# A change to a kernel

A Trainium2 kernel in raw Bass. Each change is traced through the code before it is run; then its result is given, and at the end why.

## The inputs

From the reference program:

~~~python
D_MODEL = 2048
BATCH = 1
SEQ = 256
DEPTH = 1
N_HEADS = 16
QK_NOPE_DIM = 128
QK_ROPE_DIM = 64
QK_HEAD_DIM = QK_NOPE_DIM + QK_ROPE_DIM
V_HEAD_DIM = 128
Q_LORA_RANK = 512
KV_LORA_RANK = 512
ROPE_THETA = 10000.0
Q_BLOCK = 128
POOL_WINDOWS = (2, 4, 8, 16)
POOL_GROUPS = 4
POOL_GROUP_DIM = D_MODEL // 8
POOL_WIDTH = POOL_GROUPS * POOL_GROUP_DIM
N_BRANCHES = 2
D_FF = (8 * D_MODEL + 3 * 256 - 1) // (3 * 256) * 256
EPS = 1e-6
IN_SPLITS = (Q_LORA_RANK, KV_LORA_RANK, QK_ROPE_DIM, POOL_WIDTH, N_BRANCHES * D_MODEL)
D_IN = sum(IN_SPLITS)
CHUNK = 64
SB_HEADS = 8
SB_HEAD_DIM = 128
SB_WIDTH = SB_HEADS * SB_HEAD_DIM
SGU_GROUPS = 8
SGU_GROUP_DIM = 128
SGU_WIDTH = SGU_GROUPS * SGU_GROUP_DIM
SGU_LEN = 128
D_FF_2 = 4 * D_MODEL
IN_COLS = 3 * SB_WIDTH + 2 * SGU_WIDTH + 2 * D_MODEL
_drawn_inputs = setup_inputs
def setup_inputs(seed=0):
    out = dict(first_inputs(seed))
    for name, value in second_inputs(seed + 1).items():
        if name != "x":
            out[name + "_2"] = value
    return out
def setup_inputs(seed=0):
    import zlib
    import numpy as np
    out = dict(_drawn_inputs(seed))
    spreads = {}
    factors = {'attn_norm_g': 4.413,
     'b_gate': 8.0,
     'q_a_norm_g': 8.0,
     'kv_a_norm_g': 8.0,
     'q_norm_g': 8.0,
     'k_norm_g': 8.0,
     'pool_scale': 14.532,
     'ffn_norm_g': 12.816,
     'g_q_2': 200.0,
     'g_k_2': 200.0,
     'sgu_ln_g_2': 38.384,
     'sgu_ln_b_2': 200.0,
     'b_spatial_2': 31.616,
     'g_mix_2': 5.24,
     'g_ff_2': 8.0}
    for name, (base, spread) in spreads.items():
        noise = np.random.default_rng([zlib.crc32(name.encode()), seed]).standard_normal(out[name].shape)
        drawn = base * np.exp(spread * noise) if base else spread * noise
        out[name] = __import__('jax').numpy.asarray(drawn.astype(out[name].dtype))
    for name, factor in factors.items():
        out[name] = (out[name] * factor).astype(out[name].dtype)
    return out
~~~

## The kernel

This version passes the check below. Parts that the changes do not touch are left out, as marked.

~~~python
import numpy as np
import concourse.bass as bass
from concourse import mybir
F32 = mybir.dt.float32
F32R = mybir.dt.float32r
I32 = mybir.dt.int32
ALU = mybir.AluOpType
ACT = mybir.ActivationFunctionType
AX = mybir.AxisListType
P = 128
TOK = 2
S = TOK * P
D = 2048
KC = D // P
N = 512
EPS = 1e-6
Q_RANK, KV_RANK, ROPE, POOL = 512, 512, 64, 1024
NOPE, VDIM, HEADS = 128, 128, 16
QK = NOPE + ROPE
HALF = ROPE // 2
POOL_WINDOWS = (2, 4, 8, 16)
D_FF = 5632
COL_KV = Q_RANK
COL_KR = COL_KV + KV_RANK
COL_POOL = COL_KR + ROPE
COL_GATE = COL_POOL + POOL
PAIRS = HEADS // 2
SM_SCALE = QK ** -0.5
SB = 1024
SB_HEADS = 8
SGU = 1024
GROUPS = 8
CHUNK = 64
D_FF2 = 8192
COL_U = 3 * SB
COL_VS = COL_U + SGU
COL_GATE2 = COL_VS + SGU
SB_SCALE = 128 ** -0.5
RAW = 4
SPLIT = 4
LEAD = 4
LO_CREDIT = 2 * RAW
EVAC_CREDIT = 2
NB1 = D_FF // N
NB2 = D_FF2 // N
C_ID, C_CAUSAL, C_AFTER, C_ONES, C_PAST, C_FREQ = 0, 128, 512, 640, 768, 896
C_END = 928
TWO_PI = 2 * np.pi
PI_1 = 6.28125
PI_2 = float(np.float32(np.round((TWO_PI - PI_1) * 2 ** 21) / 2 ** 21))
PI_3 = float(TWO_PI - PI_1 - PI_2)
MAGIC = 1.5 * 2 ** 23
PI_MAX = 3.1415925
FULL = (KC, N)
SHORT = (4, N)
SUB = [FULL, (4, 2 * QK), SHORT]
PLAN = [
    ("in", 1, [FULL, FULL, (KC, ROPE), FULL, FULL]),
    ("pool", 2, [(8, N), (8, N)]),
    ("heads_first", 1, SUB),
    ("heads", (PAIRS - 2) // 2, SUB + SUB),
    ("heads_last", 1, SUB),
    ("attn_o", 1, [(KC - 4, N)] * 2 + [SHORT] * 2 + [FULL] * 2),
    ("out", 1, [FULL] * 4),
    ("ffn_first", 1, [FULL, FULL]),
    ("ffn", NB1 - 2, [FULL, FULL] + [SHORT] * 4),
    ("ffn_last", 1, [FULL, FULL] + [SHORT] * 8),
    ("in2", 1, [FULL] * 10),
    ("gates2", SB_HEADS // 2 - 1, [FULL] * 2),
    ("gates2_last", 1, [FULL] * 2),
    ("mix2", 4, [(8, N), (8, N)]),
    ("out2", 1, [FULL] * 4),
    ("ffn2_first", 1, [FULL]),
    ("ffn2", NB2 - 2, [FULL] + [SHORT] * 4),
    ("ffn2_last", 1, [FULL] + [SHORT] * 8),
]
class At:
    def __init__(self, name, i=0):
        gran = panel = 0
        for stage, turns, panels in PLAN:
            sizes = [k // 2 for k, _ in panels]
            if stage == name:
                break
            gran += turns * sum(sizes)
            panel += turns * len(panels)
        self.i, self.panels = i, panels
        self.gran0, self.panel0 = gran, panel
        self.starts = [sum(sizes[:p]) for p in range(len(sizes) + 1)]
        self.per = self.starts[-1]
        assert turns == 1 or self.per % (2 * RAW) == 0
    def gran(self, p, k=0):
        return self.i * self.per + (self.gran0 + self.starts[p] + k)
    def slot(self, p, k=0):
        return (self.gran0 + self.starts[p] + k) % SPLIT
    def raw_slot(self, p, k=0):
        return (self.gran0 + self.starts[p] + k) // 2 % RAW
    def loads(self, p, k=0):
        return self.i * (16 * self.per // (2 * RAW)) + 16 * ((self.gran0 + self.starts[p] + k) // (2 * RAW) + 1)
    def end(self, p):
        return self.gran(p, self.panels[p][0] // 2)
    def panel(self, p):
        return self.i * len(self.panels) + (self.panel0 + p)
    def pair(self, p):
        return (self.panel0 + p) % 2
def two_blocks(nc, x, positions, attn_norm_g, w_in, b_gate, q_a_norm_g, w_q_b, kv_a_norm_g, w_kv_b,
# ... lines 106 to 110 left out
    def place(name, shape, dtype=F32, offset=None):
        size = 4 * int(np.prod(shape[1:]))
        if offset is None:
            offset = at_byte[0]
            at_byte[0] += (size + 31) // 32 * 32
        return nc.alloc_sbuf_tensor_at(name, shape, dtype, offset=offset)
    xres = place("xres", [P, TOK, D])
    lhs_hi = place("lhs_hi", [P, KC, S], F32R)
    lhs_lo = place("lhs_lo", [P, KC, S], F32R)
    raw = place("raw", [P, RAW, 4, N])
    w_hi = place("w_hi", [P, SPLIT, 2, N], F32R)
    w_lo = place("w_lo", [P, SPLIT, 2, N], F32R)
    mix = place("mix", [P, TOK, 2 * D])
    act_t = place("act_t", [P, KC, S])
    low_at = at_byte[0]
    low_hi = place("low_hi", [P, 8, S], F32R)
    low_lo = place("low_lo", [P, 8, S], F32R)
    qk_t = place("qk_t", [P, 16, S], offset=low_at)
    con = place("con", [P, C_END])
    cols = place("cols", [P, 16])
    small = place("small", [P, 96])
    cosd = place("cosd", [P, TOK, ROPE])
    sind = place("sind", [P, TOK, ROPE])
    krr = place("krr", [P, TOK, ROPE])
    pos_i = place("pos_i", [P, TOK], I32)
    arena = place("arena", [P, 6144])
    assert at_byte[0] <= nc.sbuf_base + nc.sbuf_bytes_remaining, at_byte[0]
    def part(start, *shape):
        size = int(np.prod(shape))
        ap = arena[:, start:start + size]
        if len(shape) == 2:
            return ap.rearrange("p (a b) -> p a b", a=shape[0])
        if len(shape) == 3:
            return ap.rearrange("p (a b c) -> p a b c", a=shape[0], b=shape[1])
        return ap
    gain = part(0, D)
    pool_a = part(2048, 4, 384)
    gain_cq = part(3584, N)
    gain_ckv = part(4096, N)
    junk = part(4608, N)
    q_rows = part(0, TOK, 2, QK)
    k_rows = part(768, TOK, 2, QK)
    v_rows = part(1536, TOK, 2, VDIM)
    q_tn = part(2048, 2, S)
    k_tn = part(2560, 2, S)
    p_t = part(2048, 2, 384)
    q_tr = part(3072, 2, S)
    k_tr = part(3584, 2, S)
    gate_tmp = part(3072, TOK, N)
    probs = part(4096, 2, 384)
    squares = part(4096, TOK, 2, QK)
    rope_a = part(4096, TOK, 2, ROPE)
    rope_b = part(4352, TOK, 2, ROPE)
    gain_q = part(5120, QK)
    gain_k = part(5312, QK)
    bias = part(5504, N)
    act_f = part(2048, TOK, N)
    hid = part(3072, TOK, N)
    vs = part(0, TOK, SGU)
    us = part(2048, TOK, SGU)
    vb = part(4096, TOK, SB)
    z_neg = part(0, 384)
    z_pos = part(384, 384)
    z_abs = part(768, 384)
    att = part(1152, 384)
# ... lines 176 to 187 left out
    ident = con[:, C_ID:C_ID + P]
    causal = con[:, C_CAUSAL:C_CAUSAL + 384]
    after = con[:, C_AFTER:C_AFTER + P]
# ... lines 191 to 194 left out
    x_inv = small[:, 72:74]
    x_ss = small[:, 74:82].rearrange("p (t b) -> p t b", t=TOK)
    inv_x = small[:, 82:90]
    kr_ss, cq_ss, cq_inv = small[:, 16:18], small[:, 18:20], small[:, 20:22]
# ... lines 199 to 202 left out
    pairs = [nc.alloc_psum_tensor(f"pair{i}", [P, TOK, N], F32) for i in range(2)]
    aux = nc.alloc_psum_tensor("aux", [P, 4, N], F32)
    third = aux[:, 2:4, :]
    sem = nc.alloc_semaphore
    raw_loaded = [sem(f"raw_loaded{r}") for r in range(RAW)]
    hi_ready = sem("hi_ready")
    lo_ready = sem("lo_ready")
    gran_used = sem("gran_used")
    evac_done = sem("evac_done")
    ident_loaded = sem("ident_loaded")
    x_loaded = [sem(f"x_loaded{b}") for b in range(4)]
    x_inv_ready = sem("x_inv_ready")
    loaded = {n: sem("loaded_" + n) for n in (
        "con", "pos", "cols", "cq", "pool", "qk", "bias", "gain", "qk2", "ln")}
    side_go = sem("side_go")
    bias_used = sem("bias_used")
    sumsq = sem("sumsq")
    ms_ready = sem("ms_ready")
    rms_ready = sem("rms_ready")
    rows_ready = sem("rows_ready")
    turned = sem("turned")
    lhs_hi_ready = sem("lhs_hi_ready")
    lhs_ready = sem("lhs_ready")
    angles = sem("angles")
    sines = sem("sines")
    pool_mm = sem("pool_mm")
    pool_out = sem("pool_out")
    low_rows = sem("low_rows")
    low_turned = sem("low_turned")
    low_hi_ready = sem("low_hi_ready")
    low_ready = sem("low_ready")
    mix_ones = sem("mix_ones")
    kr_sq = sem("kr_sq")
    gate_in = sem("gate_in")
    gate_out = sem("gate_out")
    q_sq = sem("q_sq")
    kv_sq = sem("kv_sq")
    qk_done = sem("qk_done")
    qk_turned = sem("qk_turned")
    qk_copied = sem("qk_copied")
    scored = sem("scored")
    max_ready = sem("max_ready")
    exp_done = sem("exp_done")
    p_ready = sem("p_ready")
    p_turned = sem("p_turned")
    p_copied = sem("p_copied")
    av_done = sem("av_done")
    av_stored = sem("av_stored")
    act_ready = sem("act_ready")
    hid_ready = sem("hid_ready")
    hid_turned = sem("hid_turned")
    hid_hi_ready = sem("hid_hi_ready")
    hid_lo_ready = sem("hid_lo_ready")
    qk2_sq = sem("qk2_sq")
    qk2_ready = sem("qk2_ready")
    qk2_turned = sem("qk2_turned")
    qk2_copied = sem("qk2_copied")
    gelu_done = sem("gelu_done")
# ... lines 261 to 277 left out
    def token_rows(ap):
        return ap.rearrange("(t p) n -> p t n", p=P)
    block = nc.Block()
    with block:
        @block.sync
        def _(sp):
            def load(at, p, w, col, row0=0, groups=None):
                kch, n = at.panels[p]
                for g in range(kch // 4) if groups is None else groups:
                    k = 2 * g
                    sp.wait_ge(lo_ready, at.gran(p, k) + 2)
                    rows = w[bass.ds(row0 + g * 4 * P, 4 * P), bass.ds(col, n)]
                    sp.dma_start(raw[:, at.raw_slot(p, k), :, 0:n],
                                 rows.rearrange("(c p) n -> p c n", p=P)
                                 ).then_inc(raw_loaded[at.raw_slot(p, k)], 16)
            w1, w2 = w_in[0], w_in_2[0]
            at = At("in")
            sp.dma_start(ident, consts[:, C_ID:C_ID + P]).then_inc(ident_loaded, 16)
            for b in range(4):
                blk = slice(b * N, (b + 1) * N)
# ... lines 298 to 305 left out
            def sub(at, p, u):
                load(at, p, w1, u * N + COL_GATE)
                load(at, p + 1, w_q_b[0], u * (2 * QK))
                load(at, p + 2, w_kv_b[0], (u * P) * 4)
# ... lines 310 to 326 left out
            def ffn_block(at, i):
                load(at, 0, w_ffn_gate[0], i * N + N)
                load(at, 1, w_ffn_up[0], i * N + N)
                for j in range(4):
                    load(at, 2 + j, w_ffn_down[0], j * N, i * N)
# ... lines 332 to 352 left out
            def ffn2_block(at, i):
                load(at, 0, w_ff1_2[0], i * N + N)
                for j in range(4):
                    load(at, 1 + j, w_ff2_2[0], j * N, i * N)
# ... lines 357 to 368 left out
        def _(pool):
            def to_all(dst, row, what):
                pool.dma_start(dst, row.partition_broadcast(P)).then_inc(loaded[what], 16)
            pool.dma_start(con[:, P:C_END], consts[:, P:C_END]).then_inc(loaded["con"], 16)
            with nc.allow_non_contiguous_dma("a few columns"):
# ... lines 374 to 403 left out
        def _(act):
            def hi(at, p, k0, k1, after_panel=None):
                for k in range(k0, k1):
                    width = at.panels[p][1] if after_panel is None else after_panel
                    act.wait_ge(raw_loaded[at.raw_slot(p, k)], at.loads(p, k))
                    act.wait_ge(gran_used, at.gran(p, k) + 1)
                    h = (at.gran0 + at.starts[p] + k) % 2
                    nc.scalar.activation(w_hi[:, at.slot(p, k), :, 0:width],
                                         raw[:, at.raw_slot(p, k), 2 * h:2 * h + 2, 0:width],
                                         ACT.Copy).then_inc(hi_ready, 1)
            def panel_done(at, p):
                act.wait_ge(gran_used, at.end(p) + SPLIT)
            def root(n_before, dst, src):
                act.wait_ge(ms_ready, n_before + 1)
                nc.scalar.activation(dst, src, ACT.Sqrt).then_inc(rms_ready, 1)
            def squares_of(b, at=None, p=None):
                if at is not None:
                    act.wait_ge(evac_done, at.panel(p) + 1 + EVAC_CREDIT)
                for t in range(TOK):
                    nc.scalar.activation(mix[:, 1, 2 * D - N:2 * D], xres[:, t, b * N:(b + 1) * N],
                                         ACT.Square, accum_out=x_ss[:, t, b:b + 1])
                    act.drain()
                if b == 3:
                    act.sem_inc(sumsq, 1)
            def x_norm(n_roots):
                root(n_roots, x_inv, x_inv)
            def piece(r, p, free=None):
                act.wait_ge(turned, 8 * r + p + 1)
                if free is not None:
                    act.wait_ge(gran_used, free)
                kq, t = p // 2, p % 2
                nc.scalar.activation(lhs_hi[:, 4 * kq:4 * kq + 4, t * P:(t + 1) * P],
                                     aux[:, p % 4, :].rearrange("p (c t) -> p c t", c=4),
                                     ACT.Copy).then_inc(lhs_hi_ready, 1)
            def pieces(r, kq, free=None):
                piece(r, 2 * kq, free)
                piece(r, 2 * kq + 1, free)
            def refill(kq):
                nc.scalar.activation(lhs_hi[:, 4 * kq:4 * kq + 4, :], act_t[:, 4 * kq:4 * kq + 4, :],
                                     ACT.Copy).then_inc(lhs_hi_ready, 1)
            def bridge(r, at, p, nxt, between=None):
                for kq in range(3):
                    hi(at, p, 4 + 2 * kq, 6 + 2 * kq)
                    pieces(r, kq, at.gran(p, 2 * kq + 2) + SPLIT)
                hi(at, p, 10, 12)
                if between is not None:
                    between()
                hi(nxt, 0, 4, 6)
                pieces(r, 3, at.gran(p, 8) + SPLIT)
                hi(nxt, 0, 6, 8)
            act.sem_inc(gran_used, SPLIT)
            at = At("in")
            for b in range(4):
                pieces(0, b)
                hi(at, 0, 2 * b, 2 * b + 2)
                if b:
                    squares_of(b - 1)
            squares_of(3)
            hi(at, 1, 0, 2)
            x_norm(0)
            hi(at, 1, 2, 8)
            act.wait_ge(angles, 1)
            nc.scalar.activation(cosd[:, :, 0:HALF], cosd[:, :, HALF:ROPE], ACT.Sin)
            nc.scalar.activation(sind[:, :, HALF:ROPE], sind[:, :, 0:HALF], ACT.Sin)
            act.drain().then_inc(sines, 1)
            act.wait_ge(x_inv_ready, 1)
            def low_squares(p):
                panel_done(at, p)
                for t in range(TOK):
                    nc.scalar.activation(junk, pairs[at.pair(p)][:, t, :], ACT.Square,
                                         scale=x_inv[:, t:t + 1], accum_out=cq_ss[:, t:t + 1])
                    act.drain()
                act.sem_inc(sumsq, 1)
            for p in range(2, 5):
                hi(at, p, 0, 4)
                if p == 4:
                    low_squares(3)
                    root(1, cq_inv, cq_inv)
                if p == 3:
                    panel_done(at, 2)
                    for t in range(TOK):
                        nc.scalar.activation(junk[:, 0:ROPE], pairs[at.pair(2)][:, t, 0:ROPE], ACT.Square,
                                             scale=x_inv[:, t:t + 1], accum_out=kr_ss[:, t:t + 1])
                        act.drain()
                    act.sem_inc(kr_sq, 1)
                hi(at, p, 4, 8)
                if p == 4:
                    for b in range(4):
                        act.wait_ge(pool_mm, b + 1)
                        nc.scalar.activation(act_t[:, 2 * b:2 * b + 2, :],
                                             aux[:, b, :].rearrange("p (c t) -> p c t", c=2), ACT.Copy)
                    act.drain().then_inc(pool_out, 1)
            nxt = At("pool")
            hi(nxt, 0, 0, 4)
            for j in range(8):
                act.wait_ge(pool_mm, 4 + j // 2 + 1)
                act.wait_ge(loaded["cols"], 32)
                nc.scalar.activation(low_hi[:, j, :], aux[:, j // 2, (j % 2) * S:(j % 2 + 1) * S], ACT.Copy,
                                     scale=cols[:, j:j + 1]).then_inc(low_hi_ready, 1)
            low_squares(4)
            root(2, cq_inv, cq_inv)
            with act.Fori(0, 2) as i:
                at = At("pool", i)
                for p in range(2):
                    hi(at, p, 4, 8)
            def turned_low():
                for q in range(4):
                    act.wait_ge(low_turned, q + 1)
                    c0, t = 4 * (q // 2), q % 2
                    nc.scalar.activation(low_hi[:, c0:c0 + 4, t * P:(t + 1) * P],
                                         aux[:, q, :].rearrange("p (c t) -> p c t", c=4),
                                         ACT.Copy).then_inc(low_hi_ready, 1)
            def attend_a(u):
                root(u + 2, inv, inv)
            def attend_b(u):
                act.wait_ge(qk_turned, u)
                nc.scalar.activation(q_tn, aux[:, 0, :].rearrange("p (h t) -> p h t", h=2), ACT.Copy)
                nc.scalar.activation(k_tn, aux[:, 1, :].rearrange("p (h t) -> p h t", h=2), ACT.Copy)
                nc.scalar.activation(q_tr[0:ROPE], aux[0:ROPE, 2, :].rearrange("p (h t) -> p h t", h=2),
                                     ACT.Copy)
                nc.scalar.activation(k_tr[0:ROPE], aux[0:ROPE, 3, :].rearrange("p (h t) -> p h t", h=2),
                                     ACT.Copy)
                act.drain().then_inc(qk_copied, 1)
            def attend_c(u):
                act.wait_ge(max_ready, u)
                for h in range(2):
                    for t in range(TOK):
                        c = slice(0, P) if t == 0 else slice(P, 3 * P)
                        nc.scalar.activation(probs[:, h, c], probs[:, h, c], ACT.Exp,
                                             bias=row_max[:, 2 * t + h:2 * t + h + 1],
                                             accum_out=row_sum[:, 2 * t + h:2 * t + h + 1])
                act.drain().then_inc(exp_done, 1)
            def attend_d(u):
                act.wait_ge(p_turned, u)
                nc.scalar.activation(p_t, aux[:, 2:4, 0:384], ACT.Copy).then_inc(p_copied, 1)
            def attend_e(u):
                act.wait_ge(av_done, u)
                nc.scalar.activation(act_t[:, bass.ds(u * 2 - 2, 2), :],
                                     aux[:, 0, :].rearrange("p (h t) -> p h t", h=2), ACT.Copy
                                     ).then_inc(av_stored, 1)
            def rows_q(at, p, u):
                panel_done(at, p)
                nc.scalar.activation(squares, pairs[at.pair(p)][:, :, 0:2 * QK].rearrange(
                    "p t (h d) -> p t h d", h=2), ACT.Square).then_inc(q_sq, 1)
            def rows_kv(at, p, u):
                panel_done(at, p)
                kv = pairs[at.pair(p)][:].rearrange("p t (h d) -> p t h d", h=2)
                act.wait_ge(q_sq, u * 2 + 2)
                nc.scalar.activation(squares[:, :, :, 0:NOPE], kv[:, :, :, 0:NOPE], ACT.Square)
                nc.scalar.activation(v_rows, kv[:, :, :, NOPE:NOPE + VDIM], ACT.Copy)
                act.drain().then_inc(kv_sq, 1)
# ... lines 555 to 611 left out
            def hid_turn(b, c0=0):
                for t in range(TOK):
                    act.wait_ge(hid_turned, b * 2 + t + 1)
                    nc.scalar.activation(low_hi[:, c0:c0 + 4, t * P:(t + 1) * P],
                                         aux[:, t, :].rearrange("p (c t) -> p c t", c=4),
                                         ACT.Copy).then_inc(hid_hi_ready, 1)
            def gate_function(at, p, b, func, src):
                panel_done(at, p)
                act.wait_ge(hid_ready, b + 1)
                for t in range(TOK):
                    nc.scalar.activation(act_f[:, t, :], src[:, t, :], func, scale=x_inv[:, t:t + 1])
                act.drain().then_inc(act_ready, 1)
# ... lines 624 to 631 left out
            def block(at, i, last=False):
                hi(at, 0, 4, 8)
                hid_turn(i)
                hi(at, 1, 0, 4)
                gate_function(at, 0, i + 1, ACT.Sigmoid, pairs[at.pair(0)][:])
                hi(at, 1, 4, 8)
                for j in range(4):
                    hi(at, 2 + j, 0, 2)
                    if last and j == 2:
                        hid_turn(NB1 - 1, 4)
                hi(at, 5, 2, 6)
# ... lines 643 to 660 left out
            def values2(at, p):
                panel_done(at, p)
                for t in range(TOK):
                    nc.scalar.activation(vb[:, t, (p - 8) * N:(p - 7) * N], pairs[at.pair(p)][:, t, :],
                                         ACT.Copy, scale=x_inv[:, t:t + 1])
                act.drain().then_inc(gelu_done, 1)
            def next_key(head):
                nc.scalar.activation(k_head, qk_t[:, bass.ds(head + 8, 1), :].rearrange("p a t -> p (a t)"),
                                     ACT.Copy)
                act.drain().then_inc(keys_copied, 1)
# ... lines 671 to 673 left out
            for p in range(1, 10):
                panel_done(at, p - 1)
                src = pairs[at.pair(p - 1)]
                if p <= 4:
# ... lines 678 to 685 left out
                    for t in range(TOK):
                        act.wait_ge(qk2_turned, 2 * p + t - 1)
                        nc.scalar.activation(qk_t[:, 4 * p - 4:4 * p, t * P:(t + 1) * P],
                                             aux[:, t, :].rearrange("p (c t) -> p c t", c=4),
                                             ACT.Copy).then_inc(qk2_copied, 1)
                    hi(at, p, 10, 12)
                elif p <= 8:
# ... lines 693 to 715 left out
            def head2(at, p, head, last=False):
# ... lines 717 to 730 left out
                if last:
                    for kq in range(3):
                        act.wait_ge(gran_used, at.gran(p, 2 * kq + 2) + SPLIT)
                        refill(kq)
                        if kq:
# ... lines 736 to 770 left out
            def block2(at, i, last=False):
                hi(at, 0, 4, 8)
                hid_turn(i + NB1)
                hi(at, 1, 0, 4)
                gate_function(at, 0, i + (NB1 + 1), ACT.Relu, third)
                hi(at, 1, 4, 8)
                if last:
                    hid_turn(NB1 + NB2 - 1, 4)
                hi(at, 4, 2, 6)
# ... lines 780 to 785 left out
        def _(dve):
            v = nc.vector
            def lo(at, p, k0, k1, width=None):
                for k in range(k0, k1):
                    n = at.panels[p][1] if width is None else width
                    h = (at.gran0 + at.starts[p] + k) % 2
                    dve.wait_ge(hi_ready, at.gran(p, k) + 1)
                    v.tensor_tensor(w_lo[:, at.slot(p, k), :, 0:n],
                                    raw[:, at.raw_slot(p, k), 2 * h:2 * h + 2, 0:n],
                                    w_hi[:, at.slot(p, k), :, 0:n].bitcast(F32),
                                    ALU.subtract).then_inc(lo_ready, 1)
            def panel_done(at, p):
                dve.wait_ge(gran_used, at.end(p) + SPLIT)
            def inverse_root(n_roots, dst, src, count, between=None):
                v.tensor_scalar(dst, src, 1.0 / count, EPS, ALU.mult, ALU.add).then_inc(ms_ready, 1)
                if between is not None:
                    between()
                dve.wait_ge(rms_ready, n_roots + 1)
                v.reciprocal(dst, dst)
                dve.drain()
            def x_norm(n_sums, n_roots):
                dve.wait_ge(sumsq, n_sums + 1)
                v.tensor_reduce(ss[:, 0:2], x_ss, AX.X, ALU.add)
                dve.drain()
                inverse_root(n_roots, x_inv, ss[:, 0:2], D)
                dve.sem_inc(x_inv_ready, 1)
            def gained(b):
                c = slice(b * N, (b + 1) * N)
                v.tensor_tensor(mix[:, :, c], xres[:, :, c],
                                gain[:, c].unsqueeze(1).broadcast_to([P, TOK, N]), ALU.mult
                                ).then_inc(rows_ready, 2)
            def pieces(n_hi, kq):
                for p in (2 * kq, 2 * kq + 1):
                    dst = slice(p % 2 * P, (p % 2 + 1) * P)
                    dve.wait_ge(lhs_hi_ready, n_hi + p + 1)
                    v.tensor_tensor(lhs_lo[:, 4 * kq:4 * kq + 4, dst],
                                    aux[:, p % 4, :].rearrange("p (c t) -> p c t", c=4),
                                    lhs_hi[:, 4 * kq:4 * kq + 4, dst].bitcast(F32),
                                    ALU.subtract).then_inc(lhs_ready, 1)
            def refill(n_hi, kq):
                dve.wait_ge(lhs_hi_ready, n_hi + kq + 1)
                c = slice(4 * kq, 4 * kq + 4)
                v.tensor_tensor(lhs_lo[:, c, :], act_t[:, c, :], lhs_hi[:, c, :].bitcast(F32),
                                ALU.subtract).then_inc(lhs_ready, 2)
            def bridge(n_hi, at, p, nxt, last_rows, between=None):
# ... lines 831 to 842 left out
                lo(nxt, 0, 6, 8)
            def rope(dst, src, tmp_a, tmp_b, heads):
                def table(t):
                    return t if heads is None else t.unsqueeze(2).broadcast_to([P, TOK, heads, ROPE])
                def halves(ap):
                    if heads is None:
                        return ap[:, :, 0:HALF], ap[:, :, HALF:ROPE]
                    return ap[:, :, :, 0:HALF], ap[:, :, :, HALF:ROPE]
                c, s = table(cosd[:]), table(sind[:])
                v.tensor_tensor(tmp_a, src, c, ALU.mult)
                v.tensor_tensor(halves(tmp_b)[0], halves(src)[1], halves(s)[0], ALU.mult)
                v.tensor_tensor(halves(tmp_b)[1], halves(src)[0], halves(s)[1], ALU.mult)
                dve.drain()
                v.tensor_tensor(dst, tmp_a, tmp_b, ALU.add)
                dve.drain()
# ... lines 858 to 883 left out
            def rope_tables():
                dve.wait_ge(sines, 1)
                v.tensor_copy(cosd[:, :, HALF:ROPE], cosd[:, :, 0:HALF])
                v.tensor_scalar(sind[:, :, 0:HALF], sind[:, :, HALF:ROPE], -1.0, None, ALU.mult)
# ... lines 888 to 894 left out
                lo(at, 0, 2 * b, 2 * b + 2)
            lo(at, 1, 0, 2)
            x_norm(0, 0)
            lo(at, 1, 2, 4)
            def low_norm(p, n_sums, n_roots, gains, rows):
                dve.wait_ge(sumsq, n_sums + 1)
                inverse_root(n_roots, cq_inv, cq_ss, Q_RANK)
                v.tensor_tensor(cq_inv, cq_inv, x_inv, ALU.mult)
                dve.drain()
                for t in range(TOK):
                    ins = v.scalar_tensor_tensor(rows[:, t, :], pairs[at.pair(p)][:, t, :],
                                                 cq_inv[:, t:t + 1], gains, ALU.mult, ALU.mult)
                dve.drain().then_inc(evac_done, 1)
            for p in range(1, 5):
                if p > 1:
                    lo(at, p, 0, 4)
                panel_done(at, p - 1)
                if p <= 2:
                    for t in range(TOK):
                        v.tensor_scalar(u_rows[:, t, (p - 1) * N:p * N], pairs[at.pair(p - 1)][:, t, :],
                                        x_inv[:, t:t + 1], None, ALU.mult)
                    dve.drain().then_inc(evac_done, 1)
                if p == 2:
                    rope_tables()
                if p == 3:
                    dve.wait_ge(loaded["qk"], 32)
                    dve.wait_ge(kr_sq, 1)
                    for t in range(TOK):
                        v.scalar_tensor_tensor(krr[:, t, :], pairs[at.pair(2)][:, t, 0:ROPE],
                                               x_inv[:, t:t + 1], gain_k[:, NOPE:QK], ALU.mult, ALU.mult)
                    dve.drain().then_inc(evac_done, 1)
                    ta = junk[:, 128:256].rearrange("p (t f) -> p t f", t=TOK)
                    tb = junk[:, 256:384].rearrange("p (t f) -> p t f", t=TOK)
                    rope(krr[:], krr[:], ta, tb, None)
                if p == 4:
                    dve.wait_ge(loaded["cq"], 32)
                    low_norm(3, 1, 1, gain_cq, cq_rows)
                lo(at, p, 4, 8)
                if p == 1:
                    rope_angles()
            nxt = At("pool")
            lo(nxt, 0, 0, 4)
            for j in range(8):
                dve.wait_ge(low_hi_ready, j // 2 * 2 + 2)
                v.scalar_tensor_tensor(low_lo[:, j, :], aux[:, j // 2, (j % 2) * S:(j % 2 + 1) * S],
                                       cols[:, j:j + 1], low_hi[:, j, :].bitcast(F32),
                                       ALU.mult, ALU.subtract).then_inc(low_ready, 1)
            panel_done(at, 4)
            low_norm(4, 2, 2, gain_ckv, ckv_rows)
            dve.sem_inc(low_rows, 1)
            with dve.Fori(0, 2) as i:
                at = At("pool", i)
                for p in range(2):
                    lo(at, p, 4, 8)
                    panel_done(at, p)
                    v.tensor_copy(mix[:, :, bass.ds(i * (2 * N) + p * N, N)], pairs[at.pair(p)][:]
                                  ).then_inc(evac_done, 1)
            def turned_low():
                for q in range(4):
                    dve.wait_ge(low_hi_ready, 8 + q + 1)
                    c0, t = 4 * (q // 2), q % 2
                    v.tensor_tensor(low_lo[:, c0:c0 + 4, t * P:(t + 1) * P],
                                    aux[:, q, :].rearrange("p (c t) -> p c t", c=4),
                                    low_hi[:, c0:c0 + 4, t * P:(t + 1) * P].bitcast(F32),
                                    ALU.subtract).then_inc(low_ready, 1)
            def per_head(scales, first, n):
                return scales[:, first:first + 4].rearrange("p (t h) -> p t h", t=TOK).unsqueeze(3).broadcast_to(
                    [P, TOK, 2, n])
            def attend_a(u):
                v.tensor_tensor(ss[:, 4:8].rearrange("p (t h) -> p t h", t=TOK),
                                ss[:, 4:8].rearrange("p (t h) -> p t h", t=TOK),
                                kr_ss.unsqueeze(2).broadcast_to([P, TOK, 2]), ALU.add)
                dve.drain()
                inverse_root(u + 2, inv, ss, QK)
                v.tensor_tensor(q_rows, q_rows, per_head(inv, 0, QK), ALU.mult)
                v.tensor_tensor(k_rows[:, :, :, 0:NOPE], k_rows[:, :, :, 0:NOPE], per_head(inv, 4, NOPE),
                                ALU.mult)
                v.tensor_tensor(k_rows[:, :, :, NOPE:QK], krr[:].unsqueeze(2).broadcast_to([P, TOK, 2, ROPE]),
                                per_head(inv, 4, ROPE), ALU.mult)
                dve.drain()
            def attend_b(u):
                qr = q_rows[:, :, :, NOPE:QK]
                rope(qr, qr, rope_a, rope_b, 2)
                dve.sem_inc(qk_done, 1)
# ... lines 979 to 1046 left out
            def add_branch(pair, col):
                a = mix[:, :, bass.ds(col + D, N)]
                m = mix[:, :, bass.ds(col, N)]
                v.tensor_tensor(a, a, pairs[pair][:], ALU.mult)
                dve.drain().then_inc(evac_done, 1)
                v.tensor_tensor(m, m, a, ALU.add)
                dve.drain().then_inc(rows_ready, 2)
            def add_x(at, p, col, pair=None):
                panel_done(at, p)
                xs = xres[:, :, col:col + N]
                ps = pairs[at.pair(p) if pair is None else pair][:]
                v.tensor_tensor(xs, xs, ps, ALU.add)
                dve.drain().then_inc(evac_done, 1)
# ... lines 1060 to 1078 left out
            def last_branch():
                panel_done(at, 5)
                add_branch(at.pair(5), 3 * N)
# ... lines 1082 to 1091 left out
                def last_block():
                    add_x(at, 3, 3 * N)
                    gained(3)
                bridge(n_hi, at, 3, nxt, last_block)
            out_panels(At("out"), At("ffn_first"), 20, 1)
            def hid_turn(b, c0=0):
                for t in range(TOK):
                    dve.wait_ge(hid_hi_ready, b * 2 + t + 1)
                    v.tensor_tensor(low_lo[:, c0:c0 + 4, t * P:(t + 1) * P],
                                    aux[:, t, :].rearrange("p (c t) -> p c t", c=4),
                                    low_hi[:, c0:c0 + 4, t * P:(t + 1) * P].bitcast(F32),
                                    ALU.subtract).then_inc(hid_lo_ready, 1)
            def silu_gate(at, p, b):
                dve.wait_ge(act_ready, b + 1)
                for t in range(TOK):
                    v.scalar_tensor_tensor(hid[:, t, :], pairs[at.pair(p)][:, t, :], x_inv[:, t:t + 1],
                                           act_f[:, t, :], ALU.mult, ALU.mult)
                dve.drain().then_inc(evac_done, 1)
            def times_up(at, p):
                panel_done(at, p)
                for t in range(TOK):
                    v.scalar_tensor_tensor(hid[:, t, :], pairs[at.pair(p)][:, t, :], x_inv[:, t:t + 1],
                                           hid[:, t, :], ALU.mult, ALU.mult)
                dve.drain().then_inc(evac_done, 1)
                dve.sem_inc(hid_ready, 1)
# ... lines 1117 to 1178 left out
            def panel_taken(n):
                dve.wait_ge(gelu_done, n)
                dve.sem_inc(evac_done, 1)
# ... lines 1182 to 1261 left out
            def mix_turn(at, i):
                m = mix[:, :, bass.ds(i * N, N)]
                panel_done(at, 0)
                v.tensor_tensor(m, m, pairs[at.pair(0)][:], ALU.mult)
                dve.drain().then_inc(evac_done, 1)
# ... lines 1267 to 1281 left out
            def last_mix():
                panel_done(at, 1)
                add_branch(at.pair(1), 3 * N)
# ... lines 1285 to 1287 left out
            def relu_square(at, b, src):
                dve.wait_ge(act_ready, b + 1)
                for t in range(TOK):
                    v.scalar_tensor_tensor(hid[:, t, :], src[:, t, :], x_inv[:, t:t + 1], act_f[:, t, :],
                                           ALU.mult, ALU.mult)
                dve.drain().then_inc(evac_done, 1)
                dve.sem_inc(hid_ready, 1)
# ... lines 1295 to 1297 left out
            def block2(at, i, last=False):
                lo(at, 0, 4, 8)
                hid_turn(i + NB1)
                lo(at, 1, 0, 4)
                relu_square(at, i + (NB1 + 1), third)
                for j in range(4):
                    lo(at, 1 + j, 4, 6)
                    if last and j == 1:
                        hid_turn(NB1 + NB2 - 1, 4)
                    add_x(at, 1 + j, j * N, j % 2)
# ... lines 1308 to 1316 left out
        def _(pe):
            def group(at, p, g, left, c0, ps, start, stop):
                kch, n = at.panels[p]
                hi_t, lo_t = left
                for h in range(2):
                    k = 2 * g + h
                    pe.wait_ge(lo_ready, at.gran(p, k) + 1 + LO_CREDIT)
                    s = at.slot(p, k)
                    for c in range(2):
                        ch = 2 * k + c
                        for t in range(TOK):
# ... lines 1328 to 1332 left out
                            mm = nc.tensor.matmul(ps[:, t, 0:n], x_lo, w_hi[:, s, c, 0:n], start=False,
                                                  stop=stop and ch == kch - 1)
                    mm.then_inc(gran_used, 1)
            def bank_free(at, p):
                pe.wait_ge(evac_done, at.panel(p) - 1 + EVAC_CREDIT)
            def gemm(at, p, left, c0=0, groups=None, ps=None, start=True, stop=True):
                ps = pairs[at.pair(p)] if ps is None else ps
                kch = at.panels[p][0]
                groups = range(kch // 4) if groups is None else groups
                if groups[0] == 0:
                    bank_free(at, p)
                for g in groups:
                    group(at, p, g, left, c0, ps, start, stop)
            wide, low = (lhs_hi, lhs_lo), (low_hi, low_lo)
            def turn(dst, src):
                return nc.tensor.transpose(dst, src, ident[0:src.shape[0], :])
            def pieces(r, f, kq):
                pe.wait_ge(rows_ready, 8 * r + 2 * kq + 2)
                for p in (2 * kq, 2 * kq + 1):
                    if p >= 4:
                        pe.wait_ge(lhs_ready, 8 * f + p - 3)
                    for c in range(4):
                        ins = turn(aux[:, p % 4, c * P:(c + 1) * P],
                                   mix[:, p % 2, (4 * kq + c) * P:(4 * kq + c + 1) * P])
                    ins.then_inc(turned, 1)
            def gemm_after(at, f, left, c0=0, r=None, ps=None):
                for g in range(4):
                    pe.wait_ge(lhs_ready, 8 * f + 2 * g + 2)
                    gemm(at, 0, left, c0, [g], ps)
                    if g == 1:
                        pieces(r, f, 3)
            def last_panel(at, p, r, f):
                for g in range(4):
                    gemm(at, p, wide, groups=[g])
                    if g < 3:
                        pieces(r, f, g)
            pe.wait_ge(ident_loaded, 16)
            at = At("in")
            pieces(0, 0, 0)
            for g in range(4):
                if g < 3:
                    pieces(0, 0, g + 1)
                pe.wait_ge(lhs_ready, 2 * g + 2)
                gemm(at, 0, wide, groups=[g])
            for p in range(1, 4):
                gemm(at, p, wide)
            pe.wait_ge(evac_done, 2 + EVAC_CREDIT)
            pe.wait_ge(loaded["pool"], 32)
            for c in range(8):
                dst = aux[:, c // 2, (c % 2) * S:(c % 2 + 1) * S]
                ch = slice(c * P, (c + 1) * P)
                nc.tensor.matmul(dst, u_rows[:, 0, ch], pool_a[:, c // 2, 0:S], start=True, stop=False)
                mm = nc.tensor.matmul(dst[:, P:S], u_rows[:, 1, ch], pool_a[:, c // 2, S:S + P],
                                      start=False, stop=True)
                if c % 2:
                    mm.then_inc(pool_mm, 1)
            gemm(at, 4, wide)
            pe.wait_ge(pool_out, 1)
            for j in range(8):
                dst = aux[:, j // 2, (j % 2) * S:(j % 2 + 1) * S]
                g, d = j // 2, j % 2
                for c in range(2):
                    mm = nc.tensor.matmul(dst, w_grp[:, g, c, d * P:(d + 1) * P], act_t[:, 2 * g + c, :],
                                          start=c == 0, stop=c == 1)
                if j % 2:
                    mm.then_inc(pool_mm, 1)
            with pe.Fori(0, 2) as i:
                for p in range(2):
                    for g in range(2):
                        pe.wait_ge(low_ready, 4 * g + 4)
                        gemm(At("pool", i), p, low, groups=[g])
            def turn_low():
                pe.wait_ge(low_rows, 1)
                for q in range(4):
                    rows = cq_rows if q < 2 else ckv_rows
                    for c in range(4):
                        ins = turn(aux[:, q, c * P:(c + 1) * P], rows[:, q % 2, c * P:(c + 1) * P])
                    ins.then_inc(low_turned, 1)
            def turn_qk(u):
                pe.wait_ge(qk_done, u)
                for h in range(2):
                    for t in range(TOK):
                        c = slice(h * S + t * P, h * S + (t + 1) * P)
                        turn(aux[:, 0, c], q_rows[:, t, h, 0:NOPE])
                        turn(aux[:, 1, c], k_rows[:, t, h, 0:NOPE])
                        turn(aux[0:ROPE, 2, c], q_rows[:, t, h, NOPE:QK])
                        ins = turn(aux[0:ROPE, 3, c], k_rows[:, t, h, NOPE:QK])
                ins.then_inc(qk_turned, 1)
            def score(u):
                pe.wait_ge(qk_copied, u)
                for h in range(2):
                    for t in range(TOK):
                        c = slice(0, P) if t == 0 else slice(P, 3 * P)
                        keys = slice(0, (t + 1) * P)
                        tok = slice(t * P, (t + 1) * P)
                        nc.tensor.matmul(aux[:, h, c], q_tn[:, h, tok], k_tn[:, h, keys], start=True, stop=False)
                        mm = nc.tensor.matmul(aux[:, h, c], q_tr[0:ROPE, h, tok], k_tr[0:ROPE, h, keys],
                                              start=False, stop=True)
                mm.then_inc(scored, 1)
            def turn_p(u):
                pe.wait_ge(p_ready, u)
                for h in range(2):
                    for b in range(3):
                        ins = turn(aux[:, 2 + h, b * P:(b + 1) * P], probs[:, h, b * P:(b + 1) * P])
                ins.then_inc(p_turned, 1)
            def values(u):
                pe.wait_ge(p_copied, u)
                for h in range(2):
                    dst = aux[:, 0, h * S:(h + 1) * S]
                    nc.tensor.matmul(dst, v_rows[:, 0, h, :], p_t[:, h, 0:S], start=True, stop=False)
                    mm = nc.tensor.matmul(dst[:, P:S], v_rows[:, 1, h, :], p_t[:, h, S:S + P],
                                          start=False, stop=True)
                mm.then_inc(av_done, 1)
            def sub(at, p, u, has_last):
                gemm(at, p, wide, groups=[0, 1])
# ... lines 1448 to 1492 left out
            def hid_turn(b):
                pe.wait_ge(hid_ready, b + 2)
                for t in range(TOK):
                    for c in range(4):
                        ins = turn(aux[:, t, c * P:(c + 1) * P], hid[:, t, c * P:(c + 1) * P])
                    ins.then_inc(hid_turned, 1)
            at = At("ffn_first")
            gemm_after(at, 3, wide, 0, 2)
            gemm(at, 1, wide)
            def block(at, i, last=False):
                gemm(at, 0, wide, groups=[0, 1])
                hid_turn(i)
                gemm(at, 0, wide, groups=[2, 3])
                gemm(at, 1, wide)
                pe.wait_ge(hid_lo_ready, i * 2 + 2)
                for j in range(4):
                    if last and j == 1:
                        hid_turn(NB1 - 1)
                    gemm(at, 2 + j, low)
# ... lines 1512 to 1522 left out
            def turn_qk2(p):
                pe.wait_ge(qk2_ready, p + 1)
                if p:
                    pe.wait_ge(qk2_copied, 2 * p)
                for t in range(TOK):
                    for c in range(4):
                        ins = turn(aux[:, t, c * P:(c + 1) * P], qk_rows[:, t, c * P:(c + 1) * P])
                    ins.then_inc(qk2_turned, 1)
            def turn_spatial():
                pe.wait_ge(loaded["ln"], 48)
                pe.wait_ge(qk2_copied, 8)
                for g in range(GROUPS):
                    ins = turn(aux[:, g // 4, (g % 4) * P:(g % 4 + 1) * P], ws_raw[:, g, :])
                ins.then_inc(ws_turned, 1)
            def spatial():
                pe.wait_ge(ln_done, 1)
                for g in range(GROUPS):
                    mm = nc.tensor.matmul(aux[:, g // 2, (g % 2) * S:(g % 2 + 1) * S].rearrange("p (t d) -> p t d", t=TOK),
                                          ws_t[:, g, :], vs[:, :, g * P:(g + 1) * P], start=True, stop=True)
                    if g % 2:
                        mm.then_inc(sgu_mm, 1)
            def turn_gated():
                pe.wait_ge(sgu_rows, 1)
                for c in range(8):
                    for t in range(TOK):
                        ins = turn(aux[:, c // 2, (c % 2) * S + t * P:(c % 2) * S + (t + 1) * P],
                                   us[:, t, c * P:(c + 1) * P])
                    if c % 2:
                        ins.then_inc(sgu_turned, 1)
            for p in range(1, 10):
                gemm(at, p, wide, groups=[0])
# ... lines 1554 to 1608 left out
            def block2(at, i, last=False):
                gemm(at, 0, wide, groups=[0, 1], ps=third)
                hid_turn(i + NB1)
                gemm(at, 0, wide, groups=[2, 3], ps=third)
                pe.wait_ge(hid_lo_ready, i * 2 + (2 * NB1 + 2))
                for j in range(4):
                    if last and j == 1:
                        hid_turn(NB1 + NB2 - 1)
                    gemm(at, 1 + j, low, ps=pairs[j % 2])
# ... lines 1618 to 1624 left out
_INS = ["x", "positions", "attn_norm_g", "w_in", "b_gate", "q_a_norm_g", "w_q_b", "kv_a_norm_g",
# ... lines 1626 to 1642 left out
    dst = np.arange(S)[None, :]
# ... lines 1644 to 1649 left out
def kernel(**inputs):
# ... lines 1651 to 1656 left out
    for name, a in named:
        arrays[f"in_{name}"] = a
        args.append(nc.dram_tensor(f"in_{name}", a.shape, mybir.dt.from_np(a.dtype), kind="ExternalInput").ap())
    args.append(nc.dram_tensor("out_x", (1, S, D), F32, kind="ExternalOutput").ap())
# ... lines 1661 to 1664 left out
~~~

## The check

Each version is built for the chip and then run in the instruction-level simulator with its race detector on. The run must end, and the outputs must be finite and agree with the reference within bounds. A version can fail by a data race, a semaphore race, a deadlock, NaN or inf, wrong values, a read of memory that it has not written, or a refusal by the build. The simulator fills memory that was never written with NaN and refuses most reads of bytes that still belong to an earlier tile.

## Change 1, to the kernel above

~~~diff
--- before.py
+++ after.py
@@ -55,7 +55,7 @@
 SHORT = (4, N)
 SUB = [FULL, (4, 2 * QK), SHORT]
 PLAN = [
-    ("in", 1, [FULL, FULL, (KC, ROPE), FULL, FULL]),
+    ("in", 1, [FULL, FULL, (KC, P), FULL, FULL]),
     ("pool", 2, [(8, N), (8, N)]),
     ("heads_first", 1, SUB),
     ("heads", (PAIRS - 2) // 2, SUB + SUB),
@@ -148,6 +148,7 @@
     gain_cq = part(3584, N)
     gain_ckv = part(4096, N)
     junk = part(4608, N)
+    kr_t = part(0, S)
     q_rows = part(0, TOK, 2, QK)
     k_rows = part(768, TOK, 2, QK)
     v_rows = part(1536, TOK, 2, VDIM)
@@ -233,6 +234,8 @@
     low_ready = sem("low_ready")
     mix_ones = sem("mix_ones")
     kr_sq = sem("kr_sq")
+    kr_copied = sem("kr_copied")
+    kr_turned = sem("kr_turned")
     gate_in = sem("gate_in")
     gate_out = sem("gate_out")
     q_sq = sem("q_sq")
@@ -477,15 +480,18 @@
             for p in range(2, 5):
                 hi(at, p, 0, 4)
                 if p == 4:
+                    act.wait_ge(kr_turned, 1)
+                    for t in range(TOK):
+                        nc.scalar.activation(junk[:, 0:ROPE], pairs[at.pair(2)][:, 1, t * ROPE:(t + 1) * ROPE],
+                                             ACT.Square, scale=x_inv[:, t:t + 1], accum_out=kr_ss[:, t:t + 1])
+                        act.drain()
+                    act.sem_inc(kr_sq, 1)
                     low_squares(3)
                     root(1, cq_inv, cq_inv)
                 if p == 3:
                     panel_done(at, 2)
-                    for t in range(TOK):
-                        nc.scalar.activation(junk[:, 0:ROPE], pairs[at.pair(2)][:, t, 0:ROPE], ACT.Square,
-                                             scale=x_inv[:, t:t + 1], accum_out=kr_ss[:, t:t + 1])
-                        act.drain()
-                    act.sem_inc(kr_sq, 1)
+                    nc.scalar.activation(kr_t[0:ROPE], pairs[at.pair(2)][0:ROPE, 0, 0:S], ACT.Copy
+                                         ).then_inc(kr_copied, 1)
                 hi(at, p, 4, 8)
                 if p == 4:
                     for b in range(4):
@@ -916,16 +922,14 @@
                     dve.drain().then_inc(evac_done, 1)
                 if p == 2:
                     rope_tables()
-                if p == 3:
+                if p == 4:
                     dve.wait_ge(loaded["qk"], 32)
                     dve.wait_ge(kr_sq, 1)
                     for t in range(TOK):
-                        v.scalar_tensor_tensor(krr[:, t, :], pairs[at.pair(2)][:, t, 0:ROPE],
+                        v.scalar_tensor_tensor(krr[:, t, :], pairs[at.pair(2)][:, 1, t * ROPE:(t + 1) * ROPE],
                                                x_inv[:, t:t + 1], gain_k[:, NOPE:QK], ALU.mult, ALU.mult)
                     dve.drain().then_inc(evac_done, 1)
-                    ta = junk[:, 128:256].rearrange("p (t f) -> p t f", t=TOK)
-                    tb = junk[:, 256:384].rearrange("p (t f) -> p t f", t=TOK)
-                    rope(krr[:], krr[:], ta, tb, None)
+                    rope(krr[:], krr[:], part(256, TOK, ROPE), part(384, TOK, ROPE), None)
                 if p == 4:
                     dve.wait_ge(loaded["cq"], 32)
                     low_norm(3, 1, 1, gain_cq, cq_rows)
@@ -1374,8 +1378,26 @@
                     pieces(0, 0, g + 1)
                 pe.wait_ge(lhs_ready, 2 * g + 2)
                 gemm(at, 0, wide, groups=[g])
-            for p in range(1, 4):
-                gemm(at, p, wide)
+            gemm(at, 1, wide)
+            bank_free(at, 2)
+            dst = pairs[at.pair(2)][:, 0, 0:S]
+            for k in range(KC // 2):
+                pe.wait_ge(lo_ready, at.gran(2, k) + 1 + LO_CREDIT)
+                s = at.slot(2, k)
+                for c in range(2):
+                    ch = 2 * k + c
+                    nc.tensor.matmul(dst, w_hi[:, s, c, 0:P], lhs_hi[:, ch, :], start=ch == 0, stop=False)
+                    nc.tensor.matmul(dst, w_lo[:, s, c, 0:P], lhs_hi[:, ch, :], start=False, stop=False)
+                    mm = nc.tensor.matmul(dst, w_hi[:, s, c, 0:P], lhs_lo[:, ch, :], start=False,
+                                          stop=ch == KC - 1)
+                mm.then_inc(gran_used, 1)
+            gemm(at, 3, wide, groups=[0, 1])
+            pe.wait_ge(kr_copied, 1)
+            for t in range(TOK):
+                ins = nc.tensor.transpose(pairs[at.pair(2)][:, 1, t * ROPE:(t + 1) * ROPE],
+                                          kr_t[0:ROPE, t * P:(t + 1) * P], ident[0:ROPE, 0:ROPE])
+            ins.then_inc(kr_turned, 1)
+            gemm(at, 3, wide, groups=[2, 3])
             pe.wait_ge(evac_done, 2 + EVAC_CREDIT)
             pe.wait_ge(loaded["pool"], 32)
             for c in range(8):
~~~

### Trace

1. Hunks in order.
- PLAN: "in" panel 2 widens from 64 to 128 columns.
- `kr_t = part(0, S)`: arena floats 0..255.
- Semaphores `kr_copied` and `kr_turned`.
- ACT: at p=3 a copy from pair 0, half 0 to `kr_t`; at p=4 the squares, now reading half 1.
- DVE: the `krr` block moves from p=3 to p=4, reads half 1, and has rope temporaries at arena 256..511.
- PE: panel 2 is written out by hand with the weights stationary. Panel 3 is split 2+2 groups around two transposes.

2. Width. `load`, `hi` and `lo` all take the width from `at.panels[p][1]`, so the `raw` columns 0:128, `w_hi` 0:128 and `w_lo` 0:128 are all written for panel 2. The call that loads panel 2 is in lines left out; its width comes from `load`. Columns 1024..1151 of `w_in` exist (more pool columns and then the gates follow). The first 64 are the rope key; the other 64 belong to the pool columns and land in output partitions 64..127, which nobody reads. Granule counts use only `k // 2`, so At is unchanged: panels start at granules 0, 8, 16, 24, 32.

3. Matmul shapes. `w_hi[:, s, c, 0:P]` is [128,128] stationary, `lhs_hi[:, ch, :]` is [128,256] moving, and the output is [128,256] in one 2 KiB bank (1 KiB used). The Trainium skill's PSUM page says the first matmul of a group must clear the written bits and the rest must not: `start=ch == 0` stands only on the first of the three matmuls of chunk 0, over the full 256 columns; every other one adds. The products are hi·hi, lo·hi and hi·lo, the usual three. `ch = 2 * k + c` matches `group`. Both operands are F32R.

4. Panel 2 counts. k=0 waits for `lo_ready` 16+1+8=25, k=4 for 29, k=7 for 32. These are the counts `group` uses. `mm.then_inc(gran_used, 1)` is inside the k loop, so there are eight increments. With the initial 4, `gran_used` is 28 after panel 2; ACT's `panel_done(at, 2)` waits for 24+4=28. It closes. The last matmul of k completes after the others, since matmuls finish in program order, so slot reuse is safe.

5. Is pair 0 free at panel 2? `bank_free(at, 2)` waits for 2-1+2=3, which is panel 0's evacuation by DVE. The initial evacuation credit lies in a line left out; unchanged waits rest on it. Half 1 also held panel 0, so this covers the transposes too.

6. Transposes. The source `kr_t[0:64, t*128..]` is [64,128], identity [64,64], output [128,64]: `in.T @ identity`. The contraction is over 64 partitions starting at 0. All are F32. The `kr_t` columns are tokens, so transpose t yields partitions = tokens of block t at columns t*64. ACT and DVE read exactly `[:, 1, t * ROPE:(t + 1) * ROPE]` with `x_inv[:, t:t+1]`. Values correspond. `ident` was awaited at the start of PE.

7. Does `kr_t` have an owner already? `gain` spans 0..2047. `gained(3)` increments `rows_ready`, PE's `pieces` waits for 8, and panel 2's last `gran_used` follows that; ACT writes `kr_t` after 28. So the DVE reads of `gain` are before it. The reader is PE after `kr_copied`, whose increment is on the copy itself. The next printed owner, `q_rows`, is a DVE write in the heads, behind `kr_turned` → ACT → `kr_sq` → DVE. The temporaries at 256..511 are DVE only and disjoint from `kr_t`. The definitions of `u_rows`, `w_grp` and `cq_rows` are left out; nothing printed places them in 0..511, and `gain` fills that range while the pool data is being prepared. Any placement there remains unproved.

8. Why do the temporaries move? Formerly they lay in `junk` 128..383. At p=4 ACT runs `low_squares(3)` right after `kr_sq`, writing `junk` 0..511 while DVE ropes. The new places avoid that conflict. ACT's own writes to `junk` are separated by `act.drain()`.

9. PSUM conflicts. The ACT copy reads pair 0 half 0 while PE works on panel 3 in pair 1: different banks. PE writes half 1 only after `kr_copied`. ACT reads half 1 after `kr_turned`, carried by the second transpose. DVE reads half 1 after `kr_sq`, which follows the drains, so ACT and DVE do not share the bank at once. PE's next write to pair 0 is panel 4, whose `bank_free` waits for 4-1+2=5, the third evacuation. That is now the `krr` one at p=4, still preceding `low_norm(3)`, so the order of `evac_done` is kept.

10. Could the split panel 3 and the moved block deadlock? PE needs granules 24..27 for groups 0,1: ACT does `hi(at, 3, 0, 4)` before the copy; DVE does `lo(at, 3, 0, 4)` and then only waits for panel 2. PE then waits for `kr_copied`, which ACT reaches needing only 28. PE transposes and goes to groups 2,3; ACT's `hi(at, 3, 4, 8)` waits for `gran_used` 29..32, met by groups 0,1, and DVE's `lo` follows without `kr_sq`, since that wait left p=3. Closed for p=3.

11. For p=4: `hi(at, 4, 0, 4)` waits for 33..36, and 36 comes when panel 3 is complete, after the transposes. Then `kr_turned` is already met. DVE does `lo(at, 4, 0, 4)`, `panel_done(at, 3)` = 36, then `kr_sq`, then evacuation. ACT goes on to `low_squares(3)` (its `sumsq` becomes 2) and the root; DVE's `low_norm(3, 1, 1, ...)` waits for 2, gives `ms_ready` 2, and ACT answers. PE meanwhile waits for `evac_done` 4 (panels 0,1), does the pool matmuls in `aux`, then waits for 5 in panel 4, which DVE supplies independently of it. No cycle. The sync loads depend only on `lo_ready`.

12. Split start flags. `gemm(at, 3, wide, groups=[2, 3])` skips `bank_free` because `groups[0]` is 2. The middle of `group` is left out, but other panels are already split in the same way with the defaults, and the printed stop is `stop and ch == kch - 1`. The transposes in between touch pair 0 half 1 only, so pair 1's bits stay as they were.

13. Remaining inputs of `krr`: `loaded["qk"]` is awaited in the moved block, `x_inv` is DVE's own after a drain, and `rope_tables` ran at p=2, earlier on the same engine. `rope` drains between its steps, and a drain stands before it. `kr_ss` is read later by DVE after `kr_sq`. The two new semaphores are each incremented once.

14. Weighing: no fault on the printed lines. The riskiest new access is ACT's write of `kr_t` over `gain`, closed by `panel_done(at, 2)` behind PE's `rows_ready` wait; second is the reuse of pair 0 half 1, closed by `bank_free(at, 4)`. The remaining doubt is what the left-out buffer definitions place in arena 0..511. The forecast is a pass.

Verdict before the run: it passes the check (chance of passing: 85 in 100).

### Result

The version passed the check. It also gave the right result on a Trainium2 chip.

## Why change 1 passed

A near version failed with a data race:

~~~text
RaceCondition: Single-core race (core 0)
WRITE(arena_67) without proper synchronization with prior op WRITE(arena_67) which is Activation instruction #60, but this WRITE is only synchronized with Activation instructions through #58.
Prior Instruction I-1077 : ACT Activation out=[dt.float32@arena_67_set+4608:[[6144, 128], [1, 512]], dt.float32@small_62_set+19:[[96, 128], [1, 1]]] in=[dt.float32@pair1_set+512:[[1024, 128], [1, 512]], 0, dt.float32@small_62_set+73:[[96, 128], [1, 1]], 0] func=ActivationFunctionType.Square 
[cut]
~~~

From that version to this one:

~~~diff
--- before.py
+++ after.py
@@ -930,7 +930,5 @@
                                                x_inv[:, t:t + 1], gain_k[:, NOPE:QK], ALU.mult, ALU.mult)
                     dve.drain().then_inc(evac_done, 1)
-                    ta = junk[:, 128:256].rearrange("p (t f) -> p t f", t=TOK)
-                    tb = junk[:, 256:384].rearrange("p (t f) -> p t f", t=TOK)
-                    rope(krr[:], krr[:], ta, tb, None)
+                    rope(krr[:], krr[:], part(256, TOK, ROPE), part(384, TOK, ROPE), None)
                 if p == 4:
                     dve.wait_ge(loaded["cq"], 32)
~~~

The easiest break was the scratch space of the moved rope. In the version before the change it ran at `p == 3` in `junk` floats 128..383. `lo(at, 3, 4, 8)` followed it on DVE, PE needed those granules, and ACT's `panel_done(at, 3)` waits for 36, so `low_squares(3)` could write `junk` only afterwards.

At `p == 4` that chain is gone. ACT passes `act.sem_inc(kr_sq, 1)` and goes straight on to `low_squares(3)`, while DVE, released by the same `kr_sq`, ropes. The line that keeps this right is `rope(krr[:], krr[:], part(256, TOK, ROPE), part(384, TOK, ROPE), None)`: floats 256..383 and 384..511, clear of `kr_t` at 0..255 and of `junk` at 4608..5119.

The near version kept `ta` and `tb` in `junk`. Its message names ACT's Square writing 512 floats at 4608, reading `pair1` with its sum in `small` column 19, which is `cq_ss` for t=1: `low_squares(3)`. The unordered second write is cut off, but the rope's `ta` and `tb` are the only writes to the arena that differ between the two versions, so it is the rope's write to one of them. The message gives the rule: two engines' writes to the same bytes need a synchronization between them.

`kr_t` itself overlays `gain`; DVE's reads of it come before `rows_ready` 8, which PE awaits before panel 2, and ACT writes `kr_t` only after `gran_used` 28, at the end of panel 2.

The trace in hindsight. The forecast was right. Step 8 decided it: it named `low_squares(3)` as running right after `kr_sq` and the new places as avoiding the conflict, which is the pair the near version's message points to. The waits 25, 29, 32, 28 and 36, and the evacuation counts 3, 4 and 5, recount correctly.

Step 5 leaned on an unseen initial credit, step 7 on unseen definitions of `u_rows`, `w_grp` and `cq_rows`, and step 12 on the hidden middle of `group`. The pass shows that no conflict in arena 0..511 was reported, and the right chip result agrees.

To carry over. When a block moves to a later turn of a pipelined loop, recheck who uses its scratch space at the new time: the semaphore that starts the block may also release another engine into that same space.
